# Up-projection entry after the mixing output: placement of the second plain tile's first column block, and pool assignment of the Strassen operand buffers

A Trainium2 kernel in Tile, reviewed for correctness before it was run.

## The reference

~~~python
import math
import jax, jax.numpy as jnp
from jax import lax
import numpy as np
D_MODEL = 1024
BATCH = 1
SEQ = 128
DEPTH = 2
DEC_BATCH = 1
DEC_SEQ = 1024
PAST_LEN = 128
GRID_W = 64
POS_BASE = 10000.0
D_MIX = D_MODEL
W_GROUP = D_MIX // 4
N_DIR = 2
M_HEADS = 4
M_HD = W_GROUP // M_HEADS
M_CHUNK = 64
POOL_WINDOWS = (2, 4, 8, 16)
POOL_GC = W_GROUP // len(POOL_WINDOWS)
G_HEADS = 4
G_HD = W_GROUP // G_HEADS
G_CHUNK = 128
S_HEADS = 4
S_HD = W_GROUP // S_HEADS
S_GROUPS = 2
S_STATE = 128
S_CONV = 3
S_CHUNK = 64
D_FF = 2816
FFN_CONV = 3
ALPHA = (2 * DEPTH) ** 0.25
BETA = (8 * DEPTH) ** -0.25
LN_EPS = 1e-5
M_COLS = 4 * W_GROUP + 2 * N_DIR * M_HEADS
P_COLS = W_GROUP
G_COLS = 2 * W_GROUP
S_XBC = W_GROUP + 2 * S_GROUPS * S_STATE
S_COLS = W_GROUP + S_XBC + N_DIR * S_HEADS
D_IN = M_COLS + P_COLS + G_COLS + S_COLS
kernel_name = 'hybrid_mlstm_pool_gmlp_ssd_diffusion_step'
def layer_norm(x, g=None, b=None):
    xf = x.astype(jnp.float32)
    mu = jnp.mean(xf, -1, keepdims=True)
    var = jnp.mean(jnp.square(xf - mu), -1, keepdims=True)
    y = (xf - mu) * lax.rsqrt(var + LN_EPS)
    if g is not None:
        y = y * g + b
    return y.astype(x.dtype)
def modulate(x, shift, scale):
    return layer_norm(x) * (1 + scale) + shift
def dwconv_centered(x, w, b):
    k = w.shape[0]
    pad = k // 2
    y = lax.conv_general_dilated(x, w[:, None, :], window_strides=(1,), padding=[(pad, pad)],
                                 dimension_numbers=('NWC', 'WIO', 'NWC'), feature_group_count=x.shape[-1])
    return y + b
def grid_pos_embed(rows, dim):
    f32 = jnp.float32
    quarter = dim // 4
    freq = 1.0 / (POS_BASE ** (jnp.arange(quarter, dtype=f32) / quarter))
    r = jnp.repeat(jnp.arange(rows, dtype=f32), GRID_W)
    col = jnp.tile(jnp.arange(GRID_W, dtype=f32), rows)
    def enc(pos):
        ang = pos[:, None] * freq[None, :]
        return jnp.concatenate([jnp.sin(ang), jnp.cos(ang)], -1)
    return jnp.concatenate([enc(r), enc(col)], -1)
def to_chunks(a, n_chunks, size):
    return jnp.moveaxis(a.reshape(a.shape[0], a.shape[1], n_chunks, size, *a.shape[3:]), 2, 0)
def mlstm_scan(q, k, v, ig, lf, c0, n0, m0):
    f32 = jnp.float32
    B, H, T, D = q.shape
    L = M_CHUNK
    nc = T // L
    causal = jnp.tril(jnp.ones((L, L), dtype=bool))
    def step(carry, inp):
        c, n, m = carry
        qc, kc, vc, ic, fc = inp
        b = jnp.cumsum(fc, -1)
        dmat = jnp.where(causal, b[..., :, None] - b[..., None, :] + ic[..., None, :], -jnp.inf)
        inter = b + m[..., None]
        m_q = jnp.maximum(inter, jnp.max(dmat, -1))
        w_inter = jnp.exp(inter - m_q)
        s = jnp.einsum('bhtd,bhsd->bhts', qc, kc) * jnp.exp(dmat - m_q[..., None])
        num = jnp.einsum('bhts,bhse->bhte', s, vc) + w_inter[..., None] * jnp.einsum('bhtd,bhde->bhte', qc, c)
        den = jnp.sum(s, -1) + w_inter * jnp.einsum('bhtd,bhd->bht', qc, n)
        h = num / jnp.maximum(jnp.abs(den), jnp.exp(-m_q))[..., None]
        b_last = b[..., -1]
        dec_s = b_last[..., None] - b + ic
        m_new = jnp.maximum(b_last + m, jnp.max(dec_s, -1))
        w_s = jnp.exp(dec_s - m_new[..., None])
        w_c = jnp.exp(b_last + m - m_new)
        c_new = w_c[..., None, None] * c + jnp.einsum('bhs,bhsd,bhse->bhde', w_s, kc, vc)
        n_new = w_c[..., None] * n + jnp.einsum('bhs,bhsd->bhd', w_s, kc)
        return (c_new, n_new, m_new), h
    init = (c0.astype(f32), n0.astype(f32), m0.astype(f32))
    xs = tuple(to_chunks(a, nc, L) for a in (q, k, v, ig, lf))
    (c, n, m), hs = lax.scan(step, init, xs)
    return jnp.moveaxis(hs, 0, 2).reshape(B, H, T, D), c, n, m
def mlstm_mixer(cols, b_i, b_f, norm_g, state):
    f32 = jnp.float32
    B, T, _ = cols.shape
    q, k, v, o, gates = jnp.split(cols, [W_GROUP, 2 * W_GROUP, 3 * W_GROUP, 4 * W_GROUP], axis=-1)
    heads = lambda a: a.reshape(B, T, M_HEADS, M_HD).transpose(0, 2, 1, 3).astype(f32)
    q, k, v = heads(q), heads(k) * (M_HD ** -0.5), heads(v)
    gates = gates.astype(f32).reshape(B, T, 2, N_DIR, M_HEADS)
    ig = (gates[:, :, 0] + b_i).transpose(0, 2, 3, 1)
    lf = jax.nn.log_sigmoid(gates[:, :, 1] + b_f).transpose(0, 2, 3, 1)
    c0, n0, m0 = state
    rev = lambda a: jnp.flip(a, axis=2)
    hf, cf, nf, mf = mlstm_scan(q, k, v, ig[:, 0], lf[:, 0], c0[:, 0], n0[:, 0], m0[:, 0])
    hb, cb, nb, mb = mlstm_scan(rev(q), rev(k), rev(v), rev(ig[:, 1]), rev(lf[:, 1]), c0[:, 1], n0[:, 1], m0[:, 1])
    h = hf + rev(hb)
    h = layer_norm(h).transpose(0, 2, 1, 3).reshape(B, T, W_GROUP) * norm_g
    out = jax.nn.sigmoid(o.astype(f32)) * h
    new_state = (jnp.stack([cf, cb], 1), jnp.stack([nf, nb], 1), jnp.stack([mf, mb], 1))
    return out.astype(cols.dtype), new_state
def pool_mixer(x, w_pool, scale):
    f32 = jnp.float32
    B, T, _ = x.shape
    xg = x.reshape(B, T, len(POOL_WINDOWS), POOL_GC)
    csum = jnp.concatenate([jnp.zeros((B, 1) + xg.shape[2:], f32), jnp.cumsum(xg.astype(f32), axis=1)], axis=1)
    t = jnp.arange(T)
    outs = []
    for g, w in enumerate(POOL_WINDOWS):
        lo = jnp.clip(t - w // 2, 0, T)
        hi = jnp.clip(t - w // 2 + w, 0, T)
        cg = csum[:, :, g]
        mean = (cg[:, hi] - cg[:, lo]) / (hi - lo).astype(f32)[:, None]
        outs.append(mean - xg[:, :, g].astype(f32))
    pooled = jnp.stack(outs, 2).astype(x.dtype)
    y = jnp.einsum('btgc,gcd->btgd', pooled, w_pool).reshape(B, T, W_GROUP)
    return y * scale
def gmlp_mixer(cols, w_s, b_s):
    B, T, _ = cols.shape
    u, v = jnp.split(cols, 2, axis=-1)
    v = layer_norm(v)
    vc = v.reshape(B, T // G_CHUNK, G_CHUNK, G_HEADS, G_HD)
    mixed = jnp.einsum('hts,bcshd->bcthd', w_s, vc) + b_s.T[None, None, :, :, None]
    return u * mixed.reshape(B, T, W_GROUP)
def ssd_scan(x, dt, a, bm, cm, h0):
    B, H, T, P = x.shape
    L = S_CHUNK
    nc = T // L
    causal = jnp.tril(jnp.ones((L, L), dtype=bool))
    def step(h, inp):
        xc, dtc, bc, cc = inp
        lc = jnp.cumsum(dtc * a[:, None], axis=-1)
        decay = jnp.exp(jnp.where(causal, lc[..., :, None] - lc[..., None, :], -jnp.inf))
        scores = jnp.einsum('bhtn,bhsn->bhts', cc, bc) * decay * dtc[..., None, :]
        y = jnp.einsum('bhts,bhsp->bhtp', scores, xc) + jnp.exp(lc)[..., None] * jnp.einsum('bhtn,bhpn->bhtp', cc, h)
        w_end = jnp.exp(lc[..., -1:] - lc) * dtc
        h_new = jnp.exp(lc[..., -1])[..., None, None] * h + jnp.einsum('bhs,bhsp,bhsn->bhpn', w_end, xc, bc)
        return h_new, y
    xs = tuple(to_chunks(arr, nc, L) for arr in (x, dt, bm, cm))
    h, ys = lax.scan(step, h0.astype(jnp.float32), xs)
    return jnp.moveaxis(ys, 0, 2).reshape(B, H, T, P), h
def ssd_mixer(cols, conv_w, conv_b, dt_bias, a_log, d_skip, norm_g, state):
    f32 = jnp.float32
    B, T, _ = cols.shape
    z, xbc, dtr = jnp.split(cols, [W_GROUP, W_GROUP + S_XBC], axis=-1)
    xbc = jax.nn.silu(dwconv_centered(xbc, conv_w, conv_b))
    xs, bm, cm = jnp.split(xbc, [W_GROUP, W_GROUP + S_GROUPS * S_STATE], axis=-1)
    xh = xs.reshape(B, T, S_HEADS, S_HD).transpose(0, 2, 1, 3).astype(f32)
    rep = S_HEADS // S_GROUPS
    grp = lambda arr: jnp.repeat(arr.reshape(B, T, S_GROUPS, S_STATE), rep, axis=2).transpose(0, 2, 1, 3).astype(f32)
    bh, ch = grp(bm), grp(cm)
    dt = jax.nn.softplus(dtr.astype(f32).reshape(B, T, N_DIR, S_HEADS) + dt_bias).transpose(0, 2, 3, 1)
    a = -jnp.exp(a_log.astype(f32))
    rev = lambda arr: jnp.flip(arr, axis=2)
    yf, hf = ssd_scan(xh, dt[:, 0], a[0], bh, ch, state[:, 0])
    yb, hb = ssd_scan(rev(xh), rev(dt[:, 1]), a[1], rev(bh), rev(ch), state[:, 1])
    y = yf + rev(yb) + d_skip[:, None, None] * xh
    y = y.transpose(0, 2, 1, 3).reshape(B, T, W_GROUP) * jax.nn.silu(z.astype(f32))
    yg = y.reshape(B, T, S_GROUPS, W_GROUP // S_GROUPS)
    yg = yg * lax.rsqrt(jnp.mean(jnp.square(yg), -1, keepdims=True) + LN_EPS)
    out = yg.reshape(B, T, W_GROUP) * norm_g
    return out.astype(cols.dtype), jnp.stack([hf, hb], 1)
def conv_ffn(h, w_up, conv_w, conv_b, w_down):
    u = jnp.einsum('btd,df->btf', h, w_up)
    u = dwconv_centered(u, conv_w, conv_b)
    g, val = jnp.split(u, 2, axis=-1)
    return jnp.einsum('btf,fd->btd', jax.nn.silu(g) * val, w_down)
def trunk_layer(x, cond, p, m_state, s_state):
    mod = (jnp.dot(cond, p['w_ada']) + p['b_ada'])[:, None, :]
    sh1, sc1, g1, sh2, sc2, g2 = jnp.split(mod, 6, axis=-1)
    h = modulate(x, sh1, sc1)
    cols = jnp.einsum('btd,de->bte', h, p['w_in'])
    mc, pc, gc, sc = jnp.split(cols, [M_COLS, M_COLS + P_COLS, M_COLS + P_COLS + G_COLS], axis=-1)
    y_m, m_new = mlstm_mixer(mc, p['b_igate'], p['b_fgate'], p['mlstm_norm_g'], m_state)
    y_p = pool_mixer(pc, p['w_pool'], p['pool_scale'])
    y_g = gmlp_mixer(gc, p['w_spatial'], p['b_spatial'])
    y_s, s_new = ssd_mixer(sc, p['ssd_conv_w'], p['ssd_conv_b'], p['ssd_dt_bias'], p['ssd_a_log'],
                           p['ssd_d'], p['ssd_norm_g'], s_state)
    mix = jnp.einsum('bte,ed->btd', jnp.concatenate([y_m, y_p, y_g, y_s], -1), p['w_out'])
    x = layer_norm(ALPHA * x + g1 * mix, p['ln1_g'], p['ln1_b'])
    h = modulate(x, sh2, sc2)
    ffn = conv_ffn(h, p['ffn_w_up'], p['ffn_conv_w'], p['ffn_conv_b'], p['ffn_w_down'])
    x = layer_norm(ALPHA * x + g2 * ffn, p['ln2_g'], p['ln2_b'])
    return x, m_new, s_new
def setup_inputs(seed: int = 0) -> dict:
    key = jax.random.key(seed)
    ks = iter(jax.random.split(key, 40))
    f32 = jnp.float32
    def nrm(shape, s=1.0):
        return s * jax.random.normal(next(ks), shape, f32)
    def gain(shape):
        return 1.0 + nrm(shape, 0.1)
    L = DEPTH
    x_prompt = nrm((BATCH, SEQ, D_MODEL))
    x_sample = nrm((DEC_BATCH, DEC_SEQ, D_MODEL))
    state_mlstm_c = nrm((DEC_BATCH, L, N_DIR, M_HEADS, M_HD, M_HD), 0.5)
    state_mlstm_n = nrm((DEC_BATCH, L, N_DIR, M_HEADS, M_HD), 0.5)
    state_mlstm_m = nrm((DEC_BATCH, L, N_DIR, M_HEADS), 0.5)
    state_ssd = nrm((DEC_BATCH, L, N_DIR, S_HEADS, S_HD, S_STATE), 0.5)
    c = nrm((DEC_BATCH, D_MODEL))
    c_ctx = nrm((D_MODEL,))
    w_ada = nrm((L, D_MODEL, 6 * D_MODEL), D_MODEL ** -0.5)
    b_ada = nrm((L, 6 * D_MODEL), 0.02)
    w_in = nrm((L, D_MODEL, D_IN), D_MODEL ** -0.5)
    b_igate = nrm((L, N_DIR, M_HEADS), 0.1)
    b_fgate = jnp.linspace(3.0, 6.0, M_HEADS, dtype=f32) + nrm((L, N_DIR, M_HEADS), 0.1)
    mlstm_norm_g = gain((L, W_GROUP))
    w_pool = nrm((L, len(POOL_WINDOWS), POOL_GC, POOL_GC), POOL_GC ** -0.5)
    pool_scale = gain((L, W_GROUP))
    w_spatial = nrm((L, G_HEADS, G_CHUNK, G_CHUNK), G_CHUNK ** -0.5)
    b_spatial = gain((L, G_HEADS, G_CHUNK))
    ssd_conv_w = nrm((L, S_CONV, S_XBC), S_CONV ** -0.5)
    ssd_conv_b = nrm((L, S_XBC), 0.02)
    dt0 = jnp.exp(jax.random.uniform(next(ks), (L, N_DIR, S_HEADS), f32, math.log(1e-3), math.log(1e-1)))
    ssd_dt_bias = dt0 + jnp.log(-jnp.expm1(-dt0))
    ssd_a_log = jnp.log(jax.random.uniform(next(ks), (L, N_DIR, S_HEADS), f32, 1.0, 16.0))
    ssd_d = gain((L, S_HEADS))
    ssd_norm_g = gain((L, W_GROUP))
    w_out = nrm((L, D_MIX, D_MODEL), D_MIX ** -0.5 * BETA)
    ln1_g = gain((L, D_MODEL))
    ln1_b = nrm((L, D_MODEL), 0.02)
    ffn_w_up = nrm((L, D_MODEL, 2 * D_FF), D_MODEL ** -0.5)
    ffn_conv_w = nrm((L, FFN_CONV, 2 * D_FF), FFN_CONV ** -0.5)
    ffn_conv_b = nrm((L, 2 * D_FF), 0.02)
    ffn_w_down = nrm((L, D_FF, D_MODEL), D_FF ** -0.5 * BETA)
    ln2_g = gain((L, D_MODEL))
    ln2_b = nrm((L, D_MODEL), 0.02)
    return {'x_prompt': x_prompt, 'x_sample': x_sample, 'state_mlstm_c': state_mlstm_c,
            'state_mlstm_n': state_mlstm_n, 'state_mlstm_m': state_mlstm_m, 'state_ssd': state_ssd,
            'c': c, 'c_ctx': c_ctx, 'w_ada': w_ada, 'b_ada': b_ada, 'w_in': w_in, 'b_igate': b_igate,
            'b_fgate': b_fgate, 'mlstm_norm_g': mlstm_norm_g, 'w_pool': w_pool, 'pool_scale': pool_scale,
            'w_spatial': w_spatial, 'b_spatial': b_spatial, 'ssd_conv_w': ssd_conv_w, 'ssd_conv_b': ssd_conv_b,
            'ssd_dt_bias': ssd_dt_bias, 'ssd_a_log': ssd_a_log, 'ssd_d': ssd_d, 'ssd_norm_g': ssd_norm_g,
            'w_out': w_out, 'ln1_g': ln1_g, 'ln1_b': ln1_b, 'ffn_w_up': ffn_w_up, 'ffn_conv_w': ffn_conv_w,
            'ffn_conv_b': ffn_conv_b, 'ffn_w_down': ffn_w_down, 'ln2_g': ln2_g, 'ln2_b': ln2_b}
def reference(x_prompt, x_sample, state_mlstm_c, state_mlstm_n, state_mlstm_m, state_ssd, c, c_ctx,
              w_ada, b_ada, w_in, b_igate, b_fgate, mlstm_norm_g, w_pool, pool_scale, w_spatial, b_spatial,
              ssd_conv_w, ssd_conv_b, ssd_dt_bias, ssd_a_log, ssd_d, ssd_norm_g, w_out, ln1_g, ln1_b,
              ffn_w_up, ffn_conv_w, ffn_conv_b, ffn_w_down, ln2_g, ln2_b):
    f32 = jnp.float32
    n_ctx = x_prompt.shape[0]
    t_lat = x_sample.shape[1]
    rows = t_lat // GRID_W
    y_p = x_prompt
    y_s = x_sample + grid_pos_embed(rows, D_MODEL).astype(x_sample.dtype)[None]
    cond_ctx = jax.nn.silu(c_ctx)[None, :]
    cond_lat = jax.nn.silu(c)
    zero_m = (jnp.zeros((n_ctx, N_DIR, M_HEADS, M_HD, M_HD), f32),
              jnp.zeros((n_ctx, N_DIR, M_HEADS, M_HD), f32),
              jnp.zeros((n_ctx, N_DIR, M_HEADS), f32))
    zero_s = jnp.zeros((n_ctx, N_DIR, S_HEADS, S_HD, S_STATE), f32)
    new_c, new_n, new_m, new_s = [], [], [], []
    for l in range(DEPTH):
        p = {'w_ada': w_ada[l], 'b_ada': b_ada[l], 'w_in': w_in[l], 'b_igate': b_igate[l],
             'b_fgate': b_fgate[l], 'mlstm_norm_g': mlstm_norm_g[l], 'w_pool': w_pool[l],
             'pool_scale': pool_scale[l], 'w_spatial': w_spatial[l], 'b_spatial': b_spatial[l],
             'ssd_conv_w': ssd_conv_w[l], 'ssd_conv_b': ssd_conv_b[l], 'ssd_dt_bias': ssd_dt_bias[l],
             'ssd_a_log': ssd_a_log[l], 'ssd_d': ssd_d[l], 'ssd_norm_g': ssd_norm_g[l], 'w_out': w_out[l],
             'ln1_g': ln1_g[l], 'ln1_b': ln1_b[l], 'ffn_w_up': ffn_w_up[l], 'ffn_conv_w': ffn_conv_w[l],
             'ffn_conv_b': ffn_conv_b[l], 'ffn_w_down': ffn_w_down[l], 'ln2_g': ln2_g[l], 'ln2_b': ln2_b[l]}
        y_p, (mc, mn, mm), ss = trunk_layer(y_p, cond_ctx, p, zero_m, zero_s)
        new_c.append(mc)
        new_n.append(mn)
        new_m.append(mm)
        new_s.append(ss)
        y_s, _, _ = trunk_layer(y_s, cond_lat, p,
                                (state_mlstm_c[:, l], state_mlstm_n[:, l], state_mlstm_m[:, l]),
                                state_ssd[:, l])
    return (y_p, y_s, jnp.stack(new_c, 1), jnp.stack(new_n, 1), jnp.stack(new_m, 1), jnp.stack(new_s, 1))
_drawn_inputs = setup_inputs
def setup_inputs(seed=0):
    import zlib
    import numpy as np
    out = dict(_drawn_inputs(seed))
    spreads = {}
    factors = {'state_mlstm_c': 7.792,
     'state_mlstm_n': 8.0,
     'state_mlstm_m': 8.0,
     'mlstm_norm_g': 7.219,
     'pool_scale': 4.117,
     'b_spatial': 3.19,
     'ssd_d': 8.0,
     'ssd_norm_g': 4.212,
     'ffn_conv_b': 8.0}
    for name, (base, spread) in spreads.items():
        noise = np.random.default_rng([zlib.crc32(name.encode()), seed]).standard_normal(out[name].shape)
        drawn = base * np.exp(spread * noise) if base else spread * noise
        out[name] = __import__('jax').numpy.asarray(drawn.astype(out[name].dtype))
    for name, factor in factors.items():
        out[name] = (out[name] * factor).astype(out[name].dtype)
    return out
~~~

## The kernel before

This version passed the check below.

Parts that the change does not touch are left out, as marked.

~~~python
import math
from contextlib import ExitStack
from itertools import chain
import concourse.bass as bass
import concourse.tile as tile
from concourse import mybir
from concourse._compat import with_exitstack
from concourse.masks import make_identity
F32 = mybir.dt.float32
F32R = mybir.dt.float32r
AF = mybir.ActivationFunctionType
ALU = mybir.AluOpType
ADD, SUB, MUL, MAX, MIN, POW = ALU.add, ALU.subtract, ALU.mult, ALU.max, ALU.min, ALU.pow
PS = bass.MemoryType.PSUM
P = 128
D = 1024
NL = 2
KD = D // P
NT = 9
CTX = 8
NCOL = 1160
NTOK = 1152
BLK = 386
HB = 290
HT = 2 * HB
AN = 1154
FF = 2816
NF = FF // P
EPS = 1e-5
WB = 4
ALPHA = (2 * NL) ** 0.25
NEG = -1e30
def hcol(i):
    return 2 + P * i if i < CTX else 1028
TOKP = (
# ... lines 36 to 39 left out
CONVP = (
# ... lines 41 to 45 left out
def kernel_body(ctx: ExitStack, tc: tile.TileContext, a, dump=None, layers=NL):
    nc = tc.nc
    V, S, G, T, Q = nc.vector, nc.scalar, nc.gpsimd, nc.tensor, nc.sync
    cp = ctx.enter_context(tc.tile_pool(name="const", bufs=1))
    hp = ctx.enter_context(tc.tile_pool(name="ht", bufs=1))
    wp = ctx.enter_context(tc.tile_pool(name="w", bufs=1))
    pp = ctx.enter_context(tc.tile_pool(name="psum", bufs=1, space=PS))
    def ps():
        return pp.tile([P, 512], F32, tag="ps", name="ps", bufs=5)
    def pf():
        return pp.tile([P, 512], F32, tag="pf", name="pf", bufs=3)
    def pool(name, side=None):
        return tc.tile_pool(name=name, bufs=1, side=side, reuse_waits="tile")
# ... lines 59 to 69 left out
    ident = cp.tile([P, P], F32, name="ident")
    make_identity(nc, ident)
    masks = cp.tile([P, 2, P], F32, name="masks")
# ... lines 73 to 77 left out
    pfac = cp.tile([P, 2, 7], F32, name="pfac")
# ... lines 79 to 82 left out
    half = cp.tile([P, 4], F32, name="half")
    V.memset(half, -0.5)
    HH = hp.tile([P, KD, NCOL], F32R, name="HH")
    HL = hp.tile([P, KD, NCOL], F32R, name="HL")
    PADS = ((0, 2), (1026, 1028), (1156, 1160))
# ... lines 88 to 92 left out
    condw = cp.tile([P, 2 * KD + 30], F32, name="condw")
# ... lines 94 to 97 left out
    pairs = cp.tile([P, 2], F32, name="pairs")
    V.tensor_reduce(pairs, ident.rearrange("p (q r) -> p r q", r=32)[:, 0:2, :], mybir.AxisListType.X, ADD)
    small = {}
    for l in range(layers):
        sp = cp.tile([P, 250], F32, name=f"pc{l}")
# ... lines 103 to 107 left out
    MF = [cp.tile([P, 2, 4, KD], F32, name=f"mf{l}") for l in range(layers)]
    def wprep(src, n=D, pl=None, eng=G, bufs=None):
        bufs = bufs or (KD - WB if pl else WB)
        hi = (pl or wp).tile([P, D], F32R, tag="wh", name="wh", bufs=bufs)
        lo = (pl or wp).tile([P, D], F32R, tag="wl", name="wl", bufs=bufs)
        raw = wp.tile([P, D], F32, tag="wr", name="wr", bufs=2)[:, :n]
# ... lines 114 to 142 left out
    SECT = {0: 0, 1: 1, 3: 2, 4: 3}
# ... lines 144 to 182 left out
    def stats(z, pl, bufs=2):
        st = pl.tile([P, 2, 6], F32, tag="st", name="st", bufs=2)
        for h in range(2):
            V.bn_stats(st[:, h, :], z[:, h * 512:(h + 1) * 512])
        mv = pl.tile([P, 2], F32, tag="mv", name="mv", bufs=max(bufs, 3))
        V.bn_aggr(mv, st.rearrange("p a b -> p (a b)"))
        rs = pl.tile([P, 1], F32, tag="rs", name="rs", bufs=bufs)
        rstd(rs, mv[:, 1:2])
        nm = pl.tile([P, 1], F32, tag="nm", name="nm", bufs=bufs)
        V.tensor_scalar(nm, mv[:, 0:1], rs, -1.0, MUL, MUL)
        return rs, nm, mv[:, 0:1]
    def stats_s(z, pl):
        junk = pl.tile([P, D], F32, tag="junk", name="junk")
        sums = pl.tile([P, 2], F32, tag="mv", name="sums", bufs=3)
# ... lines 197 to 199 left out
        rs = pl.tile([P, 1], F32, tag="rs", name="rs", bufs=2)
        rstd(rs, sums[:, 1:2], 1.0 / D)
        nm = pl.tile([P, 1], F32, tag="nm", name="nm", bufs=2)
# ... lines 203 to 206 left out
    def to_ht(l, which, i, xh, pl, psf=None, both=False, dve=False, spill=None, hold=lambda b: b):
# ... lines 208 to 210 left out
        for h in range(2):
            ks = slice(4 * h, 4 * h + 4)
            hf = pl.tile([P, 4, P], F32, tag="hf", name="hf", bufs=4 if both else 2)
# ... lines 214 to 244 left out
    def open_layer(l):
        es = ExitStack()
        pl = es.enter_context(pool("gates", side="right"))
        rp = pl.tile([P, 548], F32, name="rp")
        Q.dma_start(out=rp, in_=a["prow"][l].partition_broadcast(P))
        bigs = lambda n: lambda shape, name: view(pl.tile([P, 2368], F32, tag=f"big{n}", name=name), shape)
        VX = bigs(0)([P, NT, 4, 65], "vx")
        V.memset(VX[:, :, :, 64:65], 1.0)
        GT = pl.tile([P, NT, 24], F32, name="gt")
# ... lines 254 to 261 left out
    with ExitStack() as es:
        lp = es.enter_context(pool("entry"))
        posc = lp.tile([P, 512], F32, name="posc")
        for h in range(2):
            Q.dma_start(out=posc[h * 64:(h + 1) * 64, :], in_=a["posc"])
        def scratch(tag, n, dt=F32):
            return lp.tile([P, D], dt, tag=tag, name=tag, bufs=n)
# ... lines 269 to 318 left out
    def layer(l):
# ... lines 320 to 324 left out
        def big(slot, shape, name):
            if slot == 0 or slot == 1 and l > 0:
                return bigs(slot)(shape, name)
            return view(mp.tile([P, 2368], F32, tag=f"big{slot}", name=name), shape)
# ... lines 329 to 332 left out
        def ada_tile(q):
            if q % 2:
                return mp.tile([P, 1, 512], F32, tag="wa", name="wa", bufs=2)[:, 0]
            return mp.tile([P, 512], F32, tag="th", name="wa", bufs=2)
# ... lines 337 to 341 left out
        DT = mp.tile([P, NT, 16], F32, name="dt")
        GC = mp.tile([P, NT, 4, 2, 8], F32, name="gc")
# ... lines 344 to 360 left out
        XX = gx[:, 0:5].rearrange("p a b -> p (a b)").rearrange("p (a i c) -> p a i c", a=2, c=40)
# ... lines 362 to 373 left out
        LFR, IGR, BR, MR, RR, RM = R1[:, 0, :], R1[:, 1, :], R2[:, 0, :], R2[:, 1, :], R3[:, 0, :], R3[:, 1, :]
# ... lines 375 to 386 left out
        MIN_ = mp.tile([40, NT], F32, tag="min", name="min_")
# ... lines 388 to 406 left out
        RL = mp.tile([40, NT], F32, tag="rl", name="rl")
# ... lines 408 to 413 left out
        MO = mp.tile([40, 2], F32, tag="mo", name="mo")
# ... lines 415 to 421 left out
        WCR = mp.tile([40, NT], F32, tag="wcr", name="wcr")
# ... lines 423 to 426 left out
        WCM = mp.tile([P, 2, 2, NT], F32, name="wcm")
        WCS = mp.tile([P, 2, 4, NT], F32, name="wcs")
# ... lines 429 to 443 left out
        if dump is not None:
            dump("gc", GC.rearrange("p a b c d -> p (a b c d)"))
            dump("dt", DT.rearrange("p a b -> p (a b)"))
        def fm_block(w, j, pieces, dst, scale=1.0):
            p = pf()
# ... lines 449 to 452 left out
        QT, KT = big(1, [P, 2, NTOK], "qt"), big(2, [P, 2, NTOK], "kt")
# ... lines 454 to 465 left out
        def decay(i, ty, d):
            e = mp.tile([P, 4, P], F32, tag="e", name="e", bufs=3)
# ... lines 468 to 472 left out
        def mlstm_a(MS):
            Q.dma_start(out=MS[:, 0, :, 0, :], in_=a["sm_c"][l, :, :, 0, :])
            Q.dma_start(out=MS[:, 7, :, 1, :], in_=a["sm_c"][l, :, :, 1, :])
            for i in range(NT):
# ... lines 477 to 479 left out
                kt = mp.tile([P, 256], F32, tag="kt", name="kt", bufs=3)
                S.activation(kt, p[:, 0:256], AF.Copy)
                vw = mp.tile([P, 2, 4, 65], F32, tag="t2", name="vw", bufs=2)
# ... lines 483 to 490 left out
                if i == CTX:
                    co = mp.tile([P, 260], F32, tag="hn", name="co")
# ... lines 493 to 508 left out
        def mlstm_b(MS, i):
# ... lines 510 to 514 left out
            ns = mp.tile([P, 2, 4, 65], F32, tag="t2", name="ns", bufs=2)
# ... lines 516 to 541 left out
            rd = mp.tile([P, 2, 4], F32, tag="rd", name="rd", bufs=2)
# ... lines 543 to 545 left out
            hn = mp.tile([P, 2, 4, 64], F32, tag="hn", name="hn")
            G.tensor_tensor(hn, ns[:, :, :, 0:64], rd.unsqueeze(3).to_broadcast([P, 2, 4, 64]), MUL)
            hs = mp.tile([P, 256], F32, tag="hs", name="hs", bufs=2)
            V.tensor_tensor(hs, hn[:, 0].rearrange("p a b -> p (a b)"), hn[:, 1].rearrange("p a b -> p (a b)"), ADD)
            st = mp.tile([P, 4, 6], F32, tag="hst", name="hst", bufs=2)
            mv = mp.tile([P, 4, 2], F32, tag="hmv", name="hmv", bufs=2)
# ... lines 552 to 555 left out
            rs = mp.tile([P, 4], F32, tag="hrs", name="hrs", bufs=2)
# ... lines 557 to 578 left out
        def pooling():
            PL = big(4, [P, 2, 1176], "pl")
# ... lines 581 to 592 left out
            PB = big(5, [P, 2, N0], "pb")
# ... lines 594 to 616 left out
        def pool_mix():
            wpl = mp.tile([P, 2, P], F32, tag="wpl", name="wpl")
# ... lines 619 to 627 left out
        def gmlp_u():
            for m in range(2):
                w = wprep(a["wfm"][l, 12 + m])
                for j, pieces in TOKP:
                    p = pf()
                    fm(p[:, 0:BLK], w, BLK * j, BLK)
                    g = mp.tile([P, BLK], F32, tag="t2", name="gu", bufs=2)
# ... lines 635 to 638 left out
        def gmlp_v():
            wsp = mp.tile([P, 4, P], F32, name="wsp")
            Q.dma_start(out=wsp, in_=a["w_sp"][l])
            bsp = mp.tile([P, 2, P], F32, tag="wpl", name="bsp")
# ... lines 643 to 647 left out
            for i in range(NT + 1):
                if i < NT:
                    p = pf()
                    tm(p[:, 0:256], i, tg, 256)
                    st = mp.tile([P, 6], F32, tag="gst", name="gst", bufs=2)
                    mv = mp.tile([P, 2], F32, tag="gmv", name="gmv", bufs=2)
                    rs = mp.tile([P, 1], F32, tag="grs", name="grs", bufs=2)
# ... lines 655 to 657 left out
                    vn = mp.tile([P, 256], F32, tag="hs", name="vn", bufs=2)
                    V.tensor_scalar(vn, p[:, 0:256], mv[:, 0:1], rs, SUB, MUL)
                if prev is not None:
                    gu = mp.tile([P, 2, P], F32, tag="kt", name="gut", bufs=3)
# ... lines 662 to 667 left out
                    b = mp.tile([P, 2, P], F32, tag="kt", name="gb", bufs=3)
# ... lines 669 to 677 left out
        def conv_bx():
            BT, XS = big(5, [P, 2, NTOK], "bt"), big(4, [P, 2, NTOK], "xs")
# ... lines 680 to 687 left out
        MS = big(3, [P, 8, 2, 2, 65], "ms")
# ... lines 689 to 701 left out
        BT, XS = ssd_in
        CT = big(2, [P, 2, NTOK], "ct")
        WSD = mp.tile([P, NT, 2, 4], F32, name="wsd")
        DTS = DT[:, :, 8:16].rearrange("p i (d h) -> p i d h", d=2)
        V.tensor_tensor(WSD, GC[:, :, 2, :, 4:8], DTS, MUL)
        XT = big(3, [P, NT, 256], "xt")
        SS = [big(0, [P, 8, 256], "sf"), big(1, [P, 8, 256], "sb")]
        for d in range(2):
            Q.dma_start(out=SS[d][:, 7 * d, :], in_=a["s_ssd"][l, d])
        def ssd_s(i, bt, xw):
# ... lines 712 to 716 left out
            if i == CTX:
                so = mp.tile([P, 512], F32, tag="hn", name="so")
# ... lines 719 to 725 left out
        def ssd_a():
            prev = None
            for i in range(NT + 1):
                if i < NT:
# ... lines 730 to 733 left out
                    bt = mp.tile([P, 256], F32, tag="kt", name="btk", bufs=3)
                    S.activation(bt, p[:, 0:256], AF.Copy)
                    S.activation(XT[:, i, :], p[:, 256:512], AF.Copy)
                    xw = mp.tile([P, 2, 4, 64], F32, tag="t2", name="xw", bufs=2)
# ... lines 738 to 743 left out
            for i in range(7):
                for d, cur, nxt in ((0, i, i + 1), (1, 7 - i, 6 - i)):
                    t = mp.tile([P, 4, 64], F32, tag="hs", name="sst", bufs=2)
# ... lines 747 to 751 left out
        def ssd_e(i):
            e, e1 = [decay(i, 1, d) for d in range(2)]
            for d, x in enumerate((e, e1)):
                G.tensor_tensor(x, x, DTS[:, i, d].unsqueeze(2).to_broadcast([P, 4, P]), MUL)
            V.tensor_tensor(e, e, e1, ADD)
            g = ps()
            for q in range(2):
                T.matmul(g[:, q * P:(q + 1) * P], BT[:, q, tok(i)], CT[:, q, tok(i)], start=True, stop=True)
            ev = e.rearrange("p (g h) t -> p g h t", g=2)
            V.tensor_tensor(ev,
                            g[:, 0:256].rearrange("p (g t) -> p g t", g=2).unsqueeze(2).to_broadcast([P, 2, 2, P]),
                            ev, MUL)
            return e
        def ssd_y(i, e):
            py = ps()
            for h in range(4):
                T.matmul(py[:, h * 64:(h + 1) * 64], e[:, h, :], XT[:, i, h * 64:(h + 1) * 64], start=True, stop=True)
            xd = pair(i)[:, 1].rearrange("p (h e) -> p h e", h=4)
            V.tensor_tensor(xd, XT[:, i, :].rearrange("p (h e) -> p h e", h=4),
                            dsk.unsqueeze(2).to_broadcast([P, 4, 64]), MUL)
            xf = pair(i)[:, 1]
            V.tensor_tensor(xf, xf, py[:, 0:256], ADD)
            if i < CTX:
                pi = ps()
                for d in range(2):
                    for q in range(2):
                        T.matmul(pi[:, d * 256 + q * P:d * 256 + (q + 1) * P], CT[:, q, tok(i)],
                                 SS[d][:, i, q * P:(q + 1) * P], start=True, stop=True)
                yi = mp.tile([P, 2, 4, 64], F32, tag="hn", name="yi")
                V.tensor_tensor(yi, pi.rearrange("p (d h e) -> p d h e", d=2, h=4),
                                GC[:, i, 1, :, 4:8].unsqueeze(3).to_broadcast([P, 2, 4, 64]), MUL)
                V.tensor_tensor(xd, xd, yi[:, 0], ADD)
                V.tensor_tensor(xd, xd, yi[:, 1], ADD)
        def load_gates():
            return [(wprep(a["wto"][l, :, s * D:(s + 1) * D]), 2 * s, 2) for s in range(4)]
        def gate_mm(i, to):
            p = pf()
            tm(p, i, to, 512, pin)
            return p
        def gate_a(i, p):
            ym = pair(i)[:, 0]
            th = (mp.tile([P, 1, 512], F32, tag="wa", name="th", bufs=2)[:, 0] if i % 2 else
                  mp.tile([P, 512], F32, tag="th", name="th", bufs=2))
            pg = [mp.tile([P, 2, P], F32, tag="kt", name="pg", bufs=3) for _ in range(2)]
            Q.dma_start(out=ym, in_=ym_d[l][i])
            Q.dma_start(out=pg[0], in_=pl_d[l][:, :, tok(i)])
            Q.dma_start(out=pg[1], in_=gu_d[l][:, :, tok(i)])
            S.activation(th, p, AF.Tanh, scale=0.5)
            V.scalar_tensor_tensor(ym, th[:, 0:256], 1.0, ym, ADD, MUL)
            zz = th[:, 256:512]
            V.scalar_tensor_tensor(zz, zz, 1.0, p[:, 256:512], ADD, MUL)
            return zz, pg
        def gate_b(i, zz, pg):
            c0 = hcol(i)
            ym, ysr = pair(i)[:, 0], pair(i)[:, 1]
            V.tensor_tensor(ysr, ysr, zz, MUL)
            ssq = mp.tile([P, 2], F32, tag="ssq", name="ssq", bufs=2)
            for g in range(2):
                V.scalar_tensor_tensor(zz[:, 0:P], ysr[:, g * P:(g + 1) * P], 1.0, ysr[:, g * P:(g + 1) * P],
                                       MUL, MUL, accum_out=ssq[:, g:g + 1])
            rs = mp.tile([P, 2], F32, tag="srs", name="srs", bufs=2)
            rstd(rs, ssq, 1.0 / 512)
            for g in range(2):
                V.scalar_tensor_tensor(ysr[:, g * P:(g + 1) * P], ysr[:, g * P:(g + 1) * P], rs[:, g:g + 1],
                                       ng_s[:, g * P:(g + 1) * P], MUL, MUL)
            q = ps()
            for j in range(4):
                src = ym if j < 2 else ysr
                T.transpose(q[:, j * P:(j + 1) * P], src[:, (j % 2) * P:(j % 2 + 1) * P], ident)
            qv = q.rearrange("p (k t) -> p k t", k=4)
            S.activation(HH[:, 0:4, c0:c0 + P], qv, AF.Copy)
            V.tensor_tensor(HL[:, 0:4, c0:c0 + P], qv, HH.bitcast(F32)[:, 0:4, c0:c0 + P], SUB)
            for j in range(2):
                k = 4 + 2 * j
                S.activation(HH[:, k:k + 2, c0:c0 + P], pg[j], AF.Copy)
                (G if j else V).tensor_tensor(HL[:, k:k + 2, c0:c0 + P], pg[j], HH.bitcast(F32)[:, k:k + 2, c0:c0 + P], SUB)
        sa = ssd_a()
        cf = chain(fm_conv(8, 4, CT[:, 0, :], pin), fm_conv(9, 5, CT[:, 1, :], pin))
        for i in range(NT + 1):
            run(sa)
            if i % 3 < 2:
                run(cf)
            if i == 8:
                to = load_gates()
                p0 = gate_mm(0, to)
                e = {0: ssd_e(0)}
            tick(2)
        run(sa)
        tick(99)
        YP = big(4, [P, 4, 2, 256], "yp")
        ga = {}
        for i in range(NT + 1):
            if i + 1 < NT:
                e[i + 1] = ssd_e(i + 1)
            if i < NT:
                ga[i] = gate_a(i, gate_mm(i, to) if i else p0)
                ssd_y(i, e.pop(i))
            if i > 0:
                gate_b(i - 1, *ga.pop(i - 1))
        es.close()
        fs = ExitStack()
        op = fs.enter_context(pool("out"))
        ws = ExitStack()
        opw = ws.enter_context(pool("outw", side="right"))
        gb = {}
        def row(pl, tag, src, bufs=1):
            t = pl.tile([P, D], F32, tag=tag, name=tag, bufs=bufs)
            Q.dma_start(out=t, in_=src.partition_broadcast(P))
            return t
        wo = [wprep(a["wout"][l, k * P:(k + 1) * P, :], eng=V if k % 2 == 0 else G) for k in range(WB)]
        g1l = row(op, "g1", gate_d[l][0, 0], 2)
        g1c = row(op, "g1", gate_d[l][0, 1], 2)
        lng = row(op, "lng", a["lnp"][l, 0])
        lnb = row(op, "lnb", a["lnp"][l, 1])
        wo += [wprep(a["wout"][l, k * P:(k + 1) * P, :], pl=opw, eng=V if k % 2 == 0 else G) for k in range(WB, KD)]
        def project(i):
            c0 = hcol(i)
            p = [ps(), ps()]
            for k in range(KD):
                (wh, wl), xh, xl = wo[k], HH[:, k, c0:c0 + P], HL[:, k, c0:c0 + P]
                for x, w in ((xh, wh), (xh, wl), (xl, wh)):
                    for h in range(2):
                        mm(p[h], x, w[:, h * 512:(h + 1) * 512], k == 0 and w is wh and x is xh, k == KD - 1 and x is xl)
            return p
        def residual(i, p):
            g1 = g1l if i < CTX else g1c
            z = op.tile([P, D], F32, tag="z", name="z", bufs=3)
            x = op.tile([P, D], F32, tag="x", name="x", bufs=3)
            Q.dma_start(out=x, in_=xin[l][i * P:(i + 1) * P, :])
            for h in range(2):
                V.tensor_tensor(z[:, h * 512:(h + 1) * 512], p[h], g1[:, h * 512:(h + 1) * 512], MUL)
            V.scalar_tensor_tensor(z, x, ALPHA, z, MUL, ADD)
            return z, x, stats(z, op)
        def affine(i, z, x, rn):
            norm(x, z, rn)
            V.tensor_tensor(x, x, lng, MUL)
            (V if i >= 7 else G).tensor_tensor(x, x, lnb, ADD)
            Q.dma_start(out=xmid[l][i * P:(i + 1) * P, :], in_=x)
        NP = 2
        w0, u0 = {}, {}
        def row_tile(name="row"):
            return up_.tile([P, NCOL], F32, tag="row", name=name, bufs=6)
        def plain(f, j):
            if f not in w0:
                w0[f] = [wprep(a["wup"][l, f + NF * part], eng=G if f else V) for part in range(2)]
                u0[f] = row_tile("ug"), row_tile("uv")
            for part in range(2):
                p = pf()
                fm(p[:, 0:HB], w0[f][part], HB * j, HB)
                S.activation(u0[f][part][:, HB * j:HB * (j + 1)], p[:, 0:HB], AF.Copy)
        pq, st1 = {}, {}
        for i in range(NT + 2):
            if i < NT:
                pq[i] = project(i)
            if i == CTX:
                ws.close()
                us = ExitStack()
                up_ = us.enter_context(pool("up", side="right"))
            if 1 <= i <= NT:
                st1[i - 1] = residual(i - 1, pq[i - 1])
            if i == NT:
                plain(0, 0)
            if i >= 2:
                z, x, _ = st1[i - 2]
                rn2 = stats(x, op)
            if 1 <= i <= NT:
                affine(i - 1, *st1[i - 1])
            if i > NT:
                plain(0, 1)
                plain(0, 2)
                plain(1, 0)
            if i >= 2:
                norm(z, x, rn2)
                to_ht(l, 1, i - 2, z, op, pf if i < NT else ps, spill=hs_d[l],
                      **({"hold": pin} if i >= NT else {}))
        fs.close()
        ts = ExitStack()
        tpl = ts.enter_context(pool("tcomb"))
        def hi_lo(hi, lo, src, eng=V):
            S.activation(hi, src, AF.Copy)
            eng.tensor_tensor(lo, src, hi.bitcast(F32), SUB)
        def tbuf(n, dt=F32R):
            return tpl.tile([P, 2, HB], dt, tag=f"t{n}", name="tc", bufs=1)
        def sum_tile():
            return up_.tile([P, D], F32, tag="sw", name="sw")
        TC = {}
        def combos(b, r):
            t1, t2 = slice(HB * b, HB * (b + 1)), slice(HT + HB * b, HT + HB * (b + 1))
            for kp in range(2):
                n = 2 * b + kp
                ka, kb = slice(2 * kp, 2 * kp + 2), slice(4 + 2 * kp, 6 + 2 * kp)
                x2, x3, x4 = [tbuf(m, F32) for m in ((18, 19, 20), (21, 22, 23), (18, 19, 20), (22, 23))[n]] +                     ([view(sum_tile(), [P, 2, HB])] if n == 3 else [])
                x1 = r[:, ka]
                for dst, ks, t in ((x1, ka, t1), (x3, ka, t2), (x2, kb, t2), (x4, kb, t1)):
                    Q.dma_start(out=dst, in_=hs_d[l][:, ks, t])
                pin(V.tensor_tensor(x1, x3, x1, SUB))
                V.tensor_tensor(x3, x2, x3, SUB)
                V.tensor_tensor(x2, x2, x1, SUB)
                V.tensor_tensor(x4, x2, x4, SUB)
                for j, x, eng in ((0, x2, V), (1, x3, G), (2, x4, V)):
                    hi, lo = tbuf(6 * n + 2 * j), tbuf(6 * n + 2 * j + 1)
                    hi_lo(hi, lo, x, eng)
                    TC[j, b, kp] = hi, lo
        def cw(f, part):
            m = f + NF * part
            return sp[:, 26 + 4 * m:30 + 4 * m]
        def conv(f, ug, uv):
            t = []
            for part, u in ((0, ug), (1, uv)):
                c = cw(f, part)
                t.append(row_tile("cv"))
                o = t[part][:, 1:NCOL - 1]
                S.activation(o, u[:, 1:NCOL - 1], AF.Identity, scale=c[:, 1:2], bias=c[:, 3:4])
                yield
                V.scalar_tensor_tensor(o, u[:, 0:NCOL - 2], c[:, 0:1], o, MUL, ADD)
                V.scalar_tensor_tensor(o, u[:, 2:NCOL], c[:, 2:3], o, MUL, ADD)
                if part == 0:
                    S.activation(o, o, AF.Silu)
                yield
            g, v = (x[:, 2:2 + AN] for x in t)
            V.tensor_tensor(v, v, g, MUL)
            Q.dma_start(out=act_d[l][f], in_=v)
        def pieces(f, out):
            rg, rv = (wp.tile([P, D], F32, tag="wr", name="wr", bufs=2) for _ in range(2))
            Q.dma_start(out=rg, in_=a["wup"][l, f])
            Q.dma_start(out=rv, in_=a["wup"][l, f + NF])
            h0, h1 = slice(0, 512), slice(512, D)
            slots = []
            def put(src):
                n = len(out)
                if n % 2 == 0:
                    slots.append([wp.tile([P, D], F32R, tag=t, name=t, bufs=WB) for t in ("wh", "wl")])
                hi, lo = (x[:, h0 if n % 2 == 0 else h1] for x in slots[-1])
                hi_lo(hi, lo, src)
                out.append((hi, lo))
            yield
            s1, s4 = halves(sum_tile())
            G.tensor_tensor(s1, rv[:, h0], rv[:, h1], ADD)
            G.tensor_tensor(rv[:, h0], rg[:, h0], rv[:, h0], SUB)
            yield
            put(rg[:, h0])
            G.tensor_tensor(rg[:, h0], s1, rg[:, h0], SUB)
            yield
            put(rg[:, h0])
            G.tensor_tensor(s4, rg[:, h1], rg[:, h0], SUB)
            yield
            put(rg[:, h1])
            put(rv[:, h0])
            yield
            put(s1)
            yield
            put(rv[:, h1])
            put(s4)
        def product(out, w, xh, xl, first):
            wh, wl = w
            for k in range(4):
                ks = slice(k * P, (k + 1) * P)
                for n, (x, y) in enumerate(((wh, xh), (wh, xl), (wl, xh))):
                    T.matmul(out, x[:, ks], y[k], start=first and k + n == 0, stop=k == 3 and n == 2,
                             skip_group_check=not first)
        def seven(f, w, ug, uv):
            A, B, C, E = {}, {}, {}, {}
            s1, s2 = {}, {}
            cols = lambda k0, c0: [[[x[:, k0 + k, c:c + HB] for k in range(4)] for x in (HH, HL)] for c in (c0, c0 + HB)]
            x11, x21, x22, xt1 = cols(0, 0), cols(4, 0), cols(4, HT), cols(0, HT)
            t2, t3, t4 = ([[[TC[j, b, k // 2][h][:, k % 2] for k in range(4)] for h in range(2)] for b in range(2)]
                          for j in range(3))
            steps = ((A, x11, True), (B, t2, True), (A, x21, False), (B, t3, False), (C, xt1, True), (E, t4, True), (C, x22, False))
            for n, (bank, x, first) in enumerate(steps):
                for b in range(2):
                    if first:
                        bank[b] = (pf if bank is C else ps)()[:, 0:HB]
                    product(bank[b], w[n], *x[b], first)
                for b in range(2):
                    o1, o2 = slice(HB * b, HB * (b + 1)), slice(HT + HB * b, HT + HB * (b + 1))
                    q = bank[b]
                    if n == 0:
                        s1[b] = up_.tile([P, HB], F32, tag="s1", name="s1", bufs=2)
                        S.activation(s1[b], q, AF.Copy)
                    elif n == 1:
                        s2[b] = up_.tile([P, HB], F32, tag="s2", name="s2", bufs=2)
                        V.tensor_tensor(s2[b], q, s1[b], ADD)
                    elif n == 2:
                        S.activation(ug[:, o1], q, AF.Copy)
                    elif n == 3:
                        V.tensor_tensor(s1[b], q, s1[b], ADD)
                    elif n == 4:
                        V.tensor_tensor(uv[:, o2], q, s1[b], ADD)
                    elif n == 5:
                        V.tensor_tensor(uv[:, o1], s1[b], q, SUB)
                    else:
                        V.tensor_tensor(ug[:, o2], q, s2[b], ADD)
                yield
        nxt = []
        prep = pieces(NP, nxt)
        next(prep)
        plain(1, 1)
        plain(1, 2)
        t1s = [row_tile("hr").rearrange("p (k c) -> p k c", k=4) for b in range(2)]
        for b in range(2):
            combos(b, t1s[b])
        plain(0, 3)
        plain(1, 3)
        next(prep)
        for b in range(2):
            t2 = slice(HT + HB * b, HT + HB * (b + 1))
            hi_lo(HH[:, 0:4, t2], HL[:, 0:4, t2], t1s[b])
        for _ in range(2):
            next(prep, None)
        for _ in conv(0, *u0[0]):
            pass
        for _ in prep:
            pass
        cv = conv(1, *u0[1])
        groups = [[0, 1, 2], [3, 4, 5], [6, 7, 8, 9]] + [[10 + 3 * n, 11 + 3 * n, 12 + 3 * n] for n in range(4)]
        loaded = {}
        def act_split(f, r):
            hi, lo = (x[:, f % 8, :] for x in (HH, HL))
            hi_lo(hi[:, 2:2 + AN], lo[:, 2:2 + AN], r, G if f % 2 else V)
            return hi, lo
        def wdn(f, pl=None):
            return wprep(a["wdn"][l, f * P:(f + 1) * P, :], pl=pl, eng=G if f % 2 else V, bufs=3 if pl else WB)
        def ahead():
            def load(f):
                rows.append(row_tile("ar")[:, 0:AN])
                Q.dma_start(out=rows[-1], in_=act_d[l][f])
            rows, ws = [], []
            loaded[0] = [], ws
            load(0)
            yield
            load(1)
            yield
            ws.append(wdn(0))
            yield
            yield
            ws.append(wdn(1))
            loaded[0][0].append(act_split(0, rows[0]))
            yield
            loaded[0][0].append(act_split(1, rows[1]))
            load(2)
            yield
            ws.append(wdn(2))
            loaded[0][0].append(act_split(2, rows[2]))
        for f in range(NP, NF):
            ug, uv = row_tile("ug"), row_tile("uv")
            w, nxt = nxt, []
            prep = pieces(f + 1, nxt) if f + 1 < NF else ahead()
            for _ in seven(f, w, ug, uv):
                next(cv, None)
                next(prep, None)
            for _ in chain(cv, prep):
                pass
            cv = conv(f, ug, uv)
        for _ in cv:
            pass
        ts.close()
        us.close()
        es = ExitStack()
        aes = ExitStack()
        ap = aes.enter_context(pool("act", side="right"))
        cpool = es.enter_context(pool("accp"))
        ACC = cpool.tile([P, NT, D], F32, name="acc")
        tes = ExitStack()
        w2 = tes.enter_context(pool("w2"))
        rp = tes.enter_context(pool("ada"))
        def act_load(f):
            r = ap.tile([P, AN], F32, tag="row", name="ar", bufs=3)
            Q.dma_start(out=r, in_=act_d[l][f])
            return act_split(f, r)
        def down(fs_, acts, ws, i, mode):
            c0 = hcol(i)
            p = [ps(), ps()]
            n = len(fs_)
            for q in range(n):
                (ah, al), (wh, wl) = acts[q], ws[q]
                xh, xl = ah[:, c0:c0 + P], al[:, c0:c0 + P]
                for h in range(2):
                    mm(p[h], xh, wh[:, h * 512:(h + 1) * 512], q == 0, False)
                for h in range(2):
                    mm(p[h], xh, wl[:, h * 512:(h + 1) * 512], False, False)
                for h in range(2):
                    mm(p[h], xl, wh[:, h * 512:(h + 1) * 512], False, q == n - 1)
            for h in range(2):
                o = ACC[:, i, h * 512:(h + 1) * 512]
                if mode == "first":
                    S.activation(o, p[h], AF.Copy)
                elif mode == "add":
                    V.tensor_tensor(o, o, p[h], ADD)
            return p
        def wide():
            return rp.tile([P, D], F32, tag="wa", name="wa", bufs=3)
        twin = []
        def ada_tile(q):
            if q % 2 == 0:
                twin[:] = halves(wide())
            return twin[q % 2]
        ada = ada_pe(l, (5,), ada_tile, lambda: ada_tile(0))
        if l + 1 < layers:
            ada = chain(ada, ada_pe(l + 1, (0, 1), ada_tile, lambda: ada_tile(0)))
        def stage(gi):
            if gi < len(groups):
                pl = w2 if gi % 2 else None
                loaded[gi] = [act_load(f) for f in groups[gi]], [wdn(f, pl) for f in groups[gi]]
        for gi, fl in enumerate(groups):
            stage(gi + 1)
            at, ws = loaded.pop(gi)
            if gi < len(groups) - 2:
                for i in range(NT):
                    down(fl, at, ws, i, "first" if gi == 0 else "add")
                    if gi > 0:
                        next(ada, None)
                        next(ada, None)
                continue
            if gi == len(groups) - 2:
                for _ in ada:
                    pass
                g2 = None
                for i in range(NT):
                    down(fl, at, ws, i, "add")
                    if i in (0, CTX):
                        g2 = rp.tile([P, D], F32, tag="g2", name="g2")
                        Q.dma_start(out=g2, in_=gate_d[l][1, 0 if i < CTX else 1].partition_broadcast(P))
                    x = wide()
                    Q.dma_start(out=x, in_=xmid[l][i * P:(i + 1) * P, :])
                    G.tensor_tensor(ACC[:, i, :], ACC[:, i, :], g2, MUL)
                    V.scalar_tensor_tensor(ACC[:, i, :], x, ALPHA, ACC[:, i, :], MUL, ADD)
                continue
            tes.close()
            tes = ExitStack()
            tp = tes.enter_context(pool("ln2"))
            g2l = row(tp, "g2", gate_d[l][1, 0], 2)
            g2c = row(tp, "g2", gate_d[l][1, 1], 2)
            lng = row(tp, "lng", a["lnp"][l, 2])
            lnb = row(tp, "lnb", a["lnp"][l, 3])
            more = l + 1 < layers
            pq, rq = {}, {}
            for i in range(NT + 3):
                if i < NT:
                    pq[i] = down(fl, at, ws, i, None)
                if i == CTX:
                    aes.close()
                    zero_pads()
                    if more:
                        lay = lays[l + 1] = open_layer(l + 1)
                        ta = load_ta(l + 1)
                        wqs[l + 1] = [wprep(a["wfm"][l + 1, m]) for m in range(2)]
                if 1 <= i <= NT:
                    g2 = g2l if i < NT else g2c
                    o = ACC[:, i - 1, :]
                    for h in range(2):
                        hs = slice(h * 512, (h + 1) * 512)
                        z = tp.tile([P, 512], F32, tag="zr", name="zr", bufs=2)
                        V.tensor_tensor(z, pq[i - 1][h], g2[:, hs], MUL)
                        V.tensor_tensor(o[:, hs], o[:, hs], z, ADD)
                    rq[i - 1] = stats_s(o, tp) if i < CTX else stats(o, tp)
                if 2 <= i < NT + 2 and more:
                    rn2 = stats(ACC[:, i - 2, :], tp)
                if 1 <= i <= NT:
                    if more or i >= CTX:
                        rs, _, mean = rq[i - 1]
                        V.scalar_tensor_tensor(o, o, mean, lng, ADD if i < CTX else SUB, MUL)
                        V.scalar_tensor_tensor(o, o, rs, lnb, MUL, ADD)
                    else:
                        norm(o, o, rq[i - 1])
# ... lines 1216 to 1230 left out
def _layouts(x):
    import numpy as np
    L = NL
# ... lines 1234 to 1278 left out
_OUTS = {
# ... lines 1280 to 1285 left out
def kernel(**inputs):
# ... lines 1287 to 1291 left out
    for name, v in _layouts(inputs).items():
        arrays[f"in_{name}"] = v
        args[name] = nc.dram_tensor(f"in_{name}", v.shape, mybir.dt.from_np(v.dtype), kind="ExternalInput").ap()
    for name, shape in _OUTS.items():
        args[name] = nc.dram_tensor(f"out_{name}", shape, F32, kind="ExternalOutput").ap()
# ... lines 1297 to 1300 left out
    L = NL
# ... lines 1302 to 1312 left out
~~~

## The change

The change reshapes the handover from the output projection and first LayerNorm to the FFN up-projection. The call for the first column block of plain feature tile 1 is written after the last normalized tile's `to_ht`, so the last LayerNorm tile no longer has to queue behind it. Four of the combined-operand buffers, `t0` to `t3`, move from the left pool `tcomb` to the right pool `up`.

~~~diff
--- before.py
+++ after.py
@@ -918,9 +918,8 @@
                 affine(i - 1, *st1[i - 1])
             if i > NT:
                 plain(0, 1)
                 plain(0, 2)
-                plain(1, 0)
             if i >= 2:
                 norm(z, x, rn2)
                 to_ht(l, 1, i - 2, z, op, pf if i < NT else ps, spill=hs_d[l],
                       **({"hold": pin} if i >= NT else {}))
@@ -930,9 +929,9 @@
         def hi_lo(hi, lo, src, eng=V):
             S.activation(hi, src, AF.Copy)
             eng.tensor_tensor(lo, src, hi.bitcast(F32), SUB)
         def tbuf(n, dt=F32R):
-            return tpl.tile([P, 2, HB], dt, tag=f"t{n}", name="tc", bufs=1)
+            return (up_ if n < 4 else tpl).tile([P, 2, HB], dt, tag=f"t{n}", name="tc", bufs=1)
         def sum_tile():
             return up_.tile([P, D], F32, tag="sw", name="sw")
         TC = {}
         def combos(b, r):
@@ -1041,8 +1040,9 @@
                         V.tensor_tensor(uv[:, o1], s1[b], q, SUB)
                     else:
                         V.tensor_tensor(ug[:, o2], q, s2[b], ADD)
                 yield
+        plain(1, 0)
         nxt = []
         prep = pieces(NP, nxt)
         next(prep)
         plain(1, 1)
~~~

## The check

The check is the build for the chip, then a run in the instruction-level simulator with its race detector on. The run must end, and the outputs must be finite and agree with the reference within bounds. The ways it can end:

A. it passes
B. a data race: two accesses to the same memory (SBUF, PSUM or DRAM) that nothing orders, a PSUM bank conflict among them
C. a semaphore race: a wait that different increments can meet, or an increment or clear that is not ordered with a wait and can change what the wait sees
D. deadlock or hang: instructions wait on each other for ever, whether the build finds the cycle, the simulator stops, or the run times out
E. NaN or inf turns up in an output or on the way
F. wrong values: finite, but they differ from the reference by more than the check allows
G. a read of memory that was never written or still holds another tile's data, or an access out of bounds
H. the build refuses the kernel: no space, an operand or instruction that the hardware rules do not allow, or a check of the builder such as low-precision accumulation
I. the chip stops the program with an error

## The review, before the run

**SBUF space (highest risk).** `up` opens at `i == CTX` while `out` is still open, so enlarging `up` can overflow a phase other than the one the buffers serve. Sizes below are bytes per partition, padded to 32.

- Permanent pools: `HH` and `HL` take 74240, `w` takes 8×4096 + 2×4096 = 40960, and the constants about 4.4 K, for roughly 119.6 K. The Trainium skill's SBUF page gives about 208 KiB (212992) usable, which leaves about 93.4 K.
- `up` before: `row` 6×4640 = 27840, `sw` 4096, `s1` and `s2` 2×1184 each, total 36672. Four buffers of [2, 290] fp32 at 2336 each bring it to 46016.
- `tcomb`: 24×2336 = 56064 before, 20×2336 = 46720 now. `tcomb` plus `up` is 92736 in both versions, and that sum is known to build.
- `out`: `g1` 8192, `lng` and `lnb` 8192, `z` and `x` 24576, `hf` with `bufs=2` 4096, statistics about 350, total about 45.4 K. With the new `up` this is about 91.4 K, below the 92.7 K already proven. A fifth moved buffer would give about 93.8 K and would not fit.

The remaining doubt is a tile in the omitted part of `to_ht`. About 1.3 K more in `out` would still stay within the proven total.

**Tags and growth of `up`.** The names `t0` to `t3` do not collide with `row`, `sw`, `s1` or `s2`. `sw`, `s1` and `s2` are already first allocated in `up` after `tcomb` opens, so late growth of this pool is not new. `n < 4` selects only the pairs for `b=0, kp=0, j=0,1`. Raw buffers 18 to 23 stay in `tpl`, and each moved tag is allocated once per layer with one dtype.

**Lifetime.** `TC` is last read in `seven(21)`. Both `ts.close()` and `us.close()` follow it, so `t0` to `t3` live long enough in `up`. Later tiles over that space wait on the old ones through `reuse_waits="tile"`, and the memory beneath came from `outw` and older pools under the same rule.

**Slot order after the move.**
- `row`: `u0[0]` (2), `u0[1]` (2), `t1s` (2) fill the six slots in the same code order as before. `plain(1, 0)` still comes before `row_tile("hr")`.
- `wh`/`wl`, four slots: `w0[0]` takes two, `w0[1]` two, then `pieces` reuses the first. No other `wprep` lies between the old and new positions.
- `wr`, two slots: the raws of `w0[1]` still precede `rg` and `rv`, because the call sits before `prep = pieces(NP, nxt)`.
- `pf`, three banks: the order is still `plain(0,1)`, `plain(0,2)`, `plain(1,0)`, `plain(1,1)`. The last two `to_ht` calls use `ps` through `pf if i < NT else ps`, so nothing interleaves.

`plain(1, 0)` needs normalized columns 0 to 289, the `wh`/`wl` slots freed by `project(8)`, the `wr` slots freed by the high/low splits of `w0[0]`, and a `pf` bank freed by an earlier `plain` call. None of these depends on later work, so there is no slot cycle.

**Data order on `HH`/`HL`.** `plain(1, 0)` reads columns 0 to 289. The overwrite `hi_lo(HH[:, 0:4, t2], ...)` touches only columns from 580 on and comes after `plain(1, 3)`. The columns read are final once tiles 0 to 2 have passed `to_ht`, several trips earlier. Moving the call past the last `to_ht` changes no value.

**Pinned order.** `to_ht` for the last tiles uses `hold: pin`, and `combos` pins a Vector instruction. The moved call pins nothing. Its weight split is requested with `eng=G` and its evacuation is `S.activation`, so the Vector order at the pinned subtraction should not change. `pin`'s body is not shown.

**DRAM.** `hs_d` is still written by `to_ht` before `combos` reads it. The `x1` loads already went into `up` rows rather than `out` space, so their order never rested on the overlap with `out`.

**Names.** `plain`, `w0`, `u0`, `up_` and `wprep` are still bound at the new call. `u0[1]` exists before `plain(1, 1)` and `conv(1, *u0[1])`.

**Numerics.** Products, accumulation order and dtypes are unchanged.

Least trust: the simultaneous `out` plus `up` footprint, because part of `to_ht` is not visible.

Chances: A 0.87, B 0.02, C 0.01, D 0.03, E 0.005, F 0.01, G 0.01, H 0.04, I 0.005.

Forecast: A

## The result

The version passed the check. It also gave the right result on a Trainium2 chip.

## An earlier try

An earlier version of this change deadlocked:

~~~text
DeadlockException: Deadlock detected!
Tile wr_6151 (needed by I-6152, InstDMACopy from kernel.py::114) is waiting for a slot of tag 'wr' (without tag= or offset=, a tile's tag is its name) of pool 'w' (bufs=2); all of that tag's slots are held by wr_6145, wr_6146.
Tile sw_6517 (needed by I-6518, InstTensorTensor from kernel.py::988) is waiting for a slot of tag 'sw' (without tag= or offset=, a tile's tag is its name) of pool 'up' (bufs=1); all of that tag's slots are held by sw_6392.
Tile tc_6368 (needed by I-6371, InstDMACopy from kernel.py::945) is waiting for a slot of tag 't19' of pool 'tcomb' (bufs=1); all of that tag's slots are held by tc_6322.
Tile tc_6367 (needed by I-6372, InstDMACopy from kernel.py::945) is waiting for a slot of tag 't18' of pool 'tcomb' (bufs=1); all of that tag's slots are held by tc_6321.
Tile tc_6369 (needed by I-6373, InstDMACopy from kernel.py::945) is waiting for a slot of tag 't20' of pool 'tcomb' (bufs=1); all of that tag's slots are held by tc_6323.
Tile tc_6391 (needed by I-6394, InstDMACopy from kernel.py::945) is waiting for a slot of tag 't23' of pool 'tcomb' (bufs=1); all of that tag's slots are held by tc_6346.
[cut]
~~~

From that version to this one:

~~~diff
--- before.py
+++ after.py
@@ -1035,22 +1035,22 @@
                     elif n == 3:
                         V.tensor_tensor(s1[b], q, s1[b], ADD)
                     elif n == 4:
                         V.tensor_tensor(uv[:, o2], q, s1[b], ADD)
                     elif n == 5:
                         V.tensor_tensor(uv[:, o1], s1[b], q, SUB)
                     else:
                         V.tensor_tensor(ug[:, o2], q, s2[b], ADD)
                 yield
+        plain(1, 0)
         nxt = []
         prep = pieces(NP, nxt)
         next(prep)
-        plain(1, 0)
         plain(1, 1)
         plain(1, 2)
         t1s = [row_tile("hr").rearrange("p (k c) -> p k c", k=4) for b in range(2)]
         for b in range(2):
             combos(b, t1s[b])
         plain(0, 3)
         plain(1, 3)
         next(prep)
         for b in range(2):
~~~

## Which parts matter

Each of these was run through the same check:

- the change without its part at lines 922 to 922 (from `plain(1, 0)`) of the kernel before: passed the check
- the change without its part at lines 934 to 934 (from `return tpl.tile([P, 2, HB], dt, tag=f"t{n}", name="tc", bufs=1)`) of the kernel before: passed the check
- the change without its part at lines 1045 to 1045 (from `nxt = []`) of the kernel before: deadlocked ("DeadlockException: Deadlock detected! / Tile wr_6151 (needed by I-6152, InstDMACopy from kernel.py::114) is waiting for a slot of tag 'wr' (without tag= or offset=, a tile's tag is its name) of pool 'w' (bufs=2); all of that tag's slots are held by wr_6145, wr_6146. / Tile sw_6465 (needed by I-6466, InstTensorTensor from kernel.py::988) is waiting for a slot of tag 'sw' (without tag= or offset=, a tile's tag is its name) of pool 'up' (bufs=1); all of that tag's slots are held by sw_6340.")

## Why

The decisive place is the tag `wr` of pool `w`, which has two slots. The final version has `plain(1, 0)` above `prep = pieces(NP, nxt)`. It is the first call for tile 1, so `if f not in w0:` makes it call `wprep` twice, and each call takes a raw tile with `tag="wr", name="wr", bufs=2`. In code order these two come first. Then `next(prep)` allocates `rg, rv` from the same tag. The raws of `w0[1]` are free once their high/low splits have read them, so `rg` and `rv` get their slots.

The earlier try shows the slip. There `next(prep)` ran first and `plain(1, 0)` came below it. In code order the holders `rg, rv` come first and the raw of `w0[1]` is the waiter.

The numbers agree, since tiles and instructions share one count. `wr_6145, wr_6146` are adjacent, as the generator over two `wp.tile` calls makes them. Two loads follow, then a `wh`, a `wl`, and `wr_6151` with its load I-6152. So the first raw of `w0[1]` waits for `rg` and `rv`.

Those are released only after their last reads, ending in `put(rv[:, h1])`. Getting there closes the cycle, by two routes read from the code:

- The second `next(prep)` needs `sum_tile()`, tag `sw`, one slot. In code order the `sum_tile()` for `n == 3` in `combos` precedes it. The tool prints `sw_6517` waiting on `sw_6392`. `combos` is itself stuck: the `t18` to `t20` tiles of `n == 2` wait on those of `n == 0`. The first subtraction there needs `x1 = r[:, ka]`, a `row` tile. The `hr` rows follow the rows `u0[1]` in code order, and those are first written by `plain(1, 0)`, which waits for its weights.
- Each `put` writes `wh`/`wl` tiles that come after those of `w0[1]` in code order, and those wait for the raws.

The printed message shows the `wr`, `sw` and `t` waits. The `row` and `wh` links are inferred from the order of first writes; the message is cut.

The runs with a part left out agree:

- Without the added call, `plain(1, 1)` becomes the first call for tile 1, below `next(prep)`. The same `wr_6151` waits. The `sw` numbers are 52 lower, which fits one missing `plain` of two parts with one tile, 24 matmuls (if `fm`, whose body is left out, issues three for each of the 8 blocks) and one activation each.
- Without the removal inside the loop, `plain(1, 0)` runs twice. The weights are made in the loop, the second call rewrites the same columns, and it passes.
- Without the pool move it passes too. So `up_ if n < 4 else tpl` is not needed for passing, and with it the pools still fit.

Other places, by the code:

- **`wh`/`wl`:** four slots are taken by `w0[0]` and `w0[1]`. The first `put` is reached by the third `next`, below `plain(0, 3)` and `plain(1, 3)`, the last readers of those weights.
- **`HH`/`HL`:** `plain(1, 0)` reads columns 0 to 289. `hi_lo(HH[:, 0:4, t2], ...)` writes from column 580 on.
- **`t0` to `t3`:** they hold the operands for `n == 0`, `j` 0 and 1, each allocated once per layer. `ts.close()` and `us.close()` both follow the last `seven`.

Not settled: the body of `pin`, how close the footprint is to the limit, and whether the move saves time.

## On a chip

A simulator pass alone leaves open how the code behaves under a chip's real engine and DMA timing. Here the result states that this version also gave the right result on a Trainium2 chip. Nothing shown gives its speed there.

## The review in hindsight

The forecast was right. The deciding step was: "the raws of `w0[1]` still precede `rg` and `rv`, because the call sits before `prep = pieces(NP, nxt)`". The earlier try and the run without the added call both deadlock when exactly this order is reversed. The notes on `row` and `wh`/`wl` order also cover those links of that cycle; the waits on `sw` and on `t18` to `t20` are not in the review's list of slot orders.

The review gave "Least trust" to the `out` plus `up` footprint, which could not be read in full, and settled the `wr` order in one line among several. Neither step proved wrong. The runs show where the kernel is sensitive: with or without the pool move the kernel passes, while placing the call below `next(prep)` deadlocks. Two `wr` slots, both held by `rg` and `rv` across several yields, would have shown that margin before any run.

The claim that a fifth moved buffer "would not fit" rests on estimated sizes with part of `to_ht` left out; it was not run.

## What to carry to other kernels

When a call that allocates on first use is moved across a generator step, list every tag both of them take and write down the new order of first writes. A generator that holds all slots of a tag across its yields must take them after every allocation of that tag that its steps up to their release depend on, directly or through another tag. Here two slots of `wr` decided between a pass and a deadlock found at build, while the pool move made no difference to passing.
